# A change to a kernel

A Trainium2 kernel in raw Bass. Each change is traced through the code before it is run; then its result is given, and at the end why.

## The inputs

From the reference program:

~~~python
D_MODEL = 1024
BATCH = 1
SEQ = 256
DEPTH = 2
N_EVEN = (DEPTH + 1) // 2
N_ODD = DEPTH // 2
A_WIDTH = D_MODEL // 2
A_HEADS = 4
A_HEAD_DIM = A_WIDTH // A_HEADS
MLSTM_CHUNK = 128
CONV_WIDTH = 5
B_WIDTH = D_MODEL - A_WIDTH
B_GROUPS = 4
B_GROUP_DIM = B_WIDTH // B_GROUPS
SGU_CHUNK = 128
AB_IN = 4 * A_WIDTH + 4 * A_HEADS + 2 * B_WIDTH
C_HEADS = 16
C_NOPE = 64
C_ROPE = 32
C_V = 64
Q_LORA = 384
KV_LORA = 256
C_IN = Q_LORA + KV_LORA + C_ROPE
ROPE_BASE = 10000.0
Q_BLOCK = 128
D_FF = 4 * D_MODEL
EPS = 1e-6
DEPTH_2 = 1
N_HEADS = 16
HEAD_DIM = D_MODEL // N_HEADS
N_MIXERS = 2
CHUNK = 64
LEFT_CHUNKS = 8
BAND = (LEFT_CHUNKS + 1) * CHUNK
REL_CLIP = 128
N_REL = (CHUNK - 1) + REL_CLIP + 1
D_FF_2 = int(math.ceil(D_MODEL * 8 / 3 / 256) * 256)
N_A_LAYERS = (DEPTH_2 + N_MIXERS - 1) // N_MIXERS
RMS_EPS = 1e-6
_drawn_inputs = setup_inputs
def setup_inputs(seed=0):
    out = dict(first_inputs(seed))
    for name, value in second_inputs(seed + 1).items():
        if name != "x":
            out[name + "_2"] = value
    return out
def setup_inputs(seed=0):
    import zlib
    import numpy as np
    out = dict(_drawn_inputs(seed))
    spreads = {}
    factors = {'ab_norm': 2.903,
     'ab_head_g': 7.141,
     'ab_v_g': 7.022,
     'ab_bs': 7.614,
     'c_norm': 8.0,
     'c_q_g': 8.0,
     'c_kv_g': 8.0,
     'g_pre_mix_2': 3.263,
     'g_post_mix_2': 3.514,
     'g_pre_ffn_2': 3.67,
     'g_post_ffn_2': 4.847}
    for name, (base, spread) in spreads.items():
        noise = np.random.default_rng([zlib.crc32(name.encode()), seed]).standard_normal(out[name].shape)
        drawn = base * np.exp(spread * noise) if base else spread * noise
        out[name] = __import__('jax').numpy.asarray(drawn.astype(out[name].dtype))
    for name, factor in factors.items():
        out[name] = (out[name] * factor).astype(out[name].dtype)
    return out
~~~

## The kernel

This version passes the check below. Parts that the changes do not touch are left out, as marked.

~~~python
import math
from contextlib import ExitStack
import concourse.bass as bass
import numpy as np
from concourse import mybir
F32 = mybir.dt.float32
F32R = mybir.dt.float32r
I32 = mybir.dt.int32
ALU = mybir.AluOpType
ACT = mybir.ActivationFunctionType
AX = mybir.AxisListType
P = 128
D = 1024
KB = D // P
S = 256
TB = S // P
PIECE = 2048
RING = 3
EPS = 1e-6
NEG = -1.0e30
A_W, A_H, A_D, TAPS = 512, 4, 128, 5
# ... lines 22 to 31 left out
H2, HD2, CHUNK = 16, 64, 64
# ... lines 33 to 47 left out
P_QK2 = P_V2 + 4
P_O2 = P_QK2 + 8
P_GLU = P_O2 + 4
PIECES = P_GLU + 3 * GC
QK_ORDER = (0, 2, 1, 3)
T_AB, T_AMIX, T_FFN0, T_C, T_LAT, T_CMIX, T_FFN1, T_2, T_2MIX, T_GLU = range(10)
# ... lines 54 to 83 left out
PI_2 = float(np.float32(round((TWO_PI - PI_1) * 2 ** 20) / 2 ** 20))
# ... lines 85 to 87 left out
def build(nc, d, out):
    ctx = ExitStack()
    with ctx:
        def sb(name, shape, dt=F32):
            return ctx.enter_context(nc.sbuf_tensor(name, shape, dt))
        def sem(name):
            return ctx.enter_context(nc.semaphore(name))
# ... lines 95 to 103 left out
        g_act = sb("g_act", [P, 3, 2 * S])
# ... lines 105 to 160 left out
        decay = [g_act[:, :, :].rearrange("p u c -> p (u c)").rearrange("p (h c) -> p h c", h=A_H), ca(A_H, 3 * P)]
        score = g_mul[:, 0:2, :].rearrange("p u (b t) -> p u b t", b=4)
        ws_raw = g_act[:, 2, :].rearrange("p (g t) -> p g t", g=B_G)
# ... lines 164 to 208 left out
        def probT_of(h):
            return (g_act, g_mul)[h // 2 % 2][:, h % 2, :]
# ... lines 211 to 223 left out
        piece_used = sem("piece_used")
# ... lines 225 to 239 left out
        consts_ready = sem("consts_ready")
        pool_step = sem("pool_step")
        dve_step = sem("dve_step")
        act_step = sem("act_step")
        vecs_turned = sem("vecs_turned")
        cols_ready = sem("cols_ready")
        gw_hi_ready = sem("gw_hi_ready")
        gw_ready = sem("gw_ready")
        gw_zero = sem("gw_zero")
        rows_zero = sem("rows_zero")
        ss_act = sem("ss_act")
        ss_dve = sem("ss_dve")
        rstd_ready = sem("rstd_ready")
        x_ready = sem("x_ready")
        xn_ready = sem("xn_ready")
        turned = sem("turned")
        h_hi_ready = sem("h_hi_ready")
        h_lo_ready = sem("h_lo_ready")
        acc_part = sem("acc_part")
        gates_done = sem("gates_done")
        gate_abs = sem("gate_abs")
        gate_ln = sem("gate_ln")
        rows_ready = sem("rows_ready")
        cols_turned = sem("cols_turned")
        gcols_ready = sem("gcols_ready")
        evac_qk = sem("evac_qk")
        conv_done = sem("conv_done")
        conv_pool = sem("conv_pool")
        taps_ready = sem("taps_ready")
        silu_done = sem("silu_done")
        diag_ready = sem("diag_ready")
        row_spread = sem("row_spread")
        row_ready = sem("row_ready")
        gate_scaled = sem("gate_scaled")
        r_both_ready = sem("r_both_ready")
        evac_v = sem("evac_v")
        evac_oa = sem("evac_oa")
        evac_u = sem("evac_u")
        evac_vb = sem("evac_vb")
        vbn_ready = sem("vbn_ready")
        m_stored = sem("m_stored")
        m_spread = [sem(f"m_spread{back}") for back in range(2)]
        m_masked = sem("m_masked")
        w_ready = sem("w_ready")
        s_ready = sem("s_ready")
        g_ready = sem("g_ready")
        o_ready = sem("o_ready")
        unit_done = sem("unit_done")
        sgu_done = sem("sgu_done")
        sgu_read = sem("sgu_read")
        cin_half = sem("cin_half")
        rel_built = sem("rel_built")
        trig_in = sem("trig_in")
        trig_ready = sem("trig_ready")
        act_out = sem("act_out")
        mul_out = sem("mul_out")
        hid_in = sem("hid_in")
        gate_in = sem("gate_in")
        up_in = sem("up_in")
        up_half = sem("up_half")
        g_hi_ready = sem("g_hi_ready")
        g_lo_ready = sem("g_lo_ready")
        krr_ready = sem("krr_ready")
        krr_turned = sem("krr_turned")
        krT_ready = sem("krT_ready")
        kfT_rope = sem("kfT_rope")
        krr_zero = sem("krr_zero")
        evac_k = sem("evac_k")
        evac_k2 = sem("evac_k2")
        evac_vc = sem("evac_vc")
        evac_vc1 = sem("evac_vc1")
        evac_q = sem("evac_q")
        q_roped = sem("q_roped")
        qf_turned = sem("qf_turned")
        qf_ready = sem("qf_ready")
        qf_even = sem("qf_even")
        q_scaled = sem("q_scaled")
        latent_read = sem("latent_read")
        k_made = sem("k_made")
        at_s, at_max, at_exp, at_norm, at_pt, at_ptsb, at_pv = [
# ... lines 320 to 325 stand in the diff
        w_uv0 = 4 * A_W + 4 * A_H
        def rows_of(w, k0, k1):
            return w.rearrange("(k p) n -> p k n", p=P)[:, k0:k1, :]
        def cols_of(w, k0, k1, c0, c1):
            return w.rearrange("(k p) n -> p k n", p=P)[:, k0:k1, c0:c1]
        ab_w, c_w, qkv = d["ab_w_in"][0], d["c_w_in"][0], d["w_qkv_2"][0]
        SRC = {}
        for j in range(4):
            SRC[P_QK + j] = cols_of(ab_w, 0, KB, QK_ORDER[j] * CH, (QK_ORDER[j] + 1) * CH)
        for first, c0 in ((P_VA, 1024), (P_OA, 1536), (P_U, w_uv0), (P_VB, w_uv0 + B_W)):
            for j in range(2):
                half = 1 - j if first == P_OA else j
                SRC[first + j] = cols_of(ab_w, 4 * half, 4 * half + 4, c0, c0 + 512)
        for first, w in ((P_AOUT, d["ab_w_out"][0]), (P_COUT, d["c_w_out"][0]), (P_O2, d["w_o_2"][0])):
            for j in range(4):
                rows = PAIRS[T_AMIX][j] if first == P_AOUT else j
                SRC[first + j] = rows_of(w, 2 * rows, 2 * rows + 2)
        for j, (k0, k1) in enumerate(((0, 3), (3, 6), (6, 8))):
            SRC[P_CIN + j] = rows_of(c_w, k0, k1)
        for j in range(2):
            SRC[P_UKV + j] = cols_of(d["c_w_ukv"][0], 0, 2, j * 1024, (j + 1) * 1024)
        for j in range(3):
            SRC[P_UQ + j] = cols_of(d["c_w_uq"][0], 0, 3, j * 512, (j + 1) * 512)
        for j in range(8):
            c0 = (j % 2) * D + (j // 2) * CH
            SRC[P_QK2 + j] = cols_of(qkv, 0, KB, c0, c0 + CH)
        for n in range(2):
            for j in range(2):
                SRC[P_V2 + 2 * n + j] = cols_of(qkv, 4 * j, 4 * j + 4, 2 * D + n * 512, 2 * D + (n + 1) * 512)
        def width(n):
            if n in SRC:
                return SRC[n].shape[1] * SRC[n].shape[2]
            return PIECE
        def part(t, n, a):
            w = width(n)
            return t[:, n % RING, 0:w].rearrange("p (a b) -> p a b", a=a)
        def views(n, t, is_raw):
            w = t[:, n % RING, 0:width(n)]
            if not P_UKV <= n < P_UKV + 2:
                return [w]
            if is_raw:
                w = w.rearrange("p (k h v e) -> p v k h e", k=2, h=8, v=2)
            else:
                w = w.rearrange("p (k v h e) -> p v k h e", k=2, h=8, v=2)
            return [w[:, 0], w[:, 1]]
        def t_base(t):
            return sum(T_BANKS[:t])
        def turned_base(t):
            return sum(T_BANKS[s] for s in range(t) if s not in DIRECT)
        def mix_part(t, q, h, g):
            if t == T_2MIX and q < 3:
                return g[:, q, :].rearrange("p (k s) -> p k s", k=2)
            return h[:, 2 * q:2 * q + 2, :]
        def bank(b, n=1):
            return psum[:, b:b + n, :].rearrange("p b c -> p (b c)")
        def blocks(b):
            return psum[:, b, :].rearrange("p (k s) -> p k s", k=2)
        def hidden_banks(c_mod):
            return 4 + 2 * (c_mod % 2)
        def sums_of(b):
            return psum[:, b:b + 2, :].rearrange("p f (u t) -> p f t u", u=2)
        def col(name, i):
            c = VEC[name] + i
            return cols[:, c:c + 1]
        def gain(t, k):
            if t == T_AB:
                return col("ab_norm", k)
            if t == T_AMIX:
                return col("ab_head_g", k) if k < 4 else None
            if t == T_FFN0:
                return col("ffn_norm", k)
            if t == T_C:
                return col("c_norm", k)
            if t == T_LAT:
                return col("c_q_g", k) if k < 3 else col("c_kv_g", k - 3)
            if t == T_FFN1:
                return col("ffn_norm", 8 + k)
            if t == T_2:
                return gain2[:, k:k + 1]
            if t == T_GLU:
# ... lines 406 to 420 left out
        def _(sp):
            def load(n, slot, src, wide=PIECE, a=None):
                if not (isinstance(n, int) and n < RING):
                    sp.wait_ge(lo_ready, n - RING + 1)
                dst = raw[:, slot, 0:wide].rearrange("p (a b) -> p a b", a=a)
                sp.dma_start(dst, src).then_inc(arrived[slot], 16)
# ... lines 427 to 492 left out
        def _(pool):
# ... lines 494 to 507 left out
            def rms(name):
# ... lines 509 to 513 left out
                step(pool.tensor_scalar(msq[:, c0:c0 + n], ssq[:, c0:c0 + n], 1.0 / w, EPS, ALU.mult, ALU.add))
# ... lines 515 to 519 left out
            for i in range(HALF):
                ins = pool.memset(freq[:, i:i + 1], float(np.float32(10000.0) ** np.float32(-i / HALF)))
            ins.then_inc(consts_ready, 1)
            def conv(j):
                pool.wait_ge(taps_ready, j + 1)
                dst = qk_conv[:, 2 * QK_ORDER[j] + 1, :]
                for t in range(1, TAPS):
                    ins = pool.tensor_tensor(dst, dst, taps[:, j % 2, (t - 1) * S:t * S], ALU.add)
# ... lines 528 to 569 left out
            for tb in range(TB):
# ... lines 571 to 574 left out
                pool.tensor_scalar(q_scale[:, tb:tb + 1], rstd[:, cq:cq + 1], float(C_QK) ** -0.5, rstd[:, c:c + 1],
# ... lines 576 to 591 left out
            def rms_halves(name, i):
                c0, _, w = JOBS[name]
                pool.wait_ge(ss_act, SS_ACT.index(f"{name}h") + 1)
                step(pool.tensor_scalar(msq_h[:, i:i + 1], ssq_h[:, i:i + 1], 1.0 / w, EPS, ALU.mult, ALU.add))
                pool.wait_ge(ss_act, SS_ACT.index(name) + 1)
                step(pool.tensor_scalar(msq[:, c0:c0 + 1], ssq[:, c0:c0 + 1], 1.0 / w, msq_h[:, i:i + 1],
                                        ALU.mult, ALU.add))
# ... lines 599 to 607 left out
        def _(act):
# ... lines 609 to 613 left out
            def hi(n):
# ... lines 615 to 619 left out
                for dst, src in zip(views(n, w_hi, False), views(n, raw, True)):
                    ins = act.activation(dst, src, ACT.Copy)
# ... lines 622 to 650 left out
            def squares(src, c, scale=1.0, to=ssq):
# ... lines 652 to 654 left out
                act.activation(junk[:, 0:src.shape[-1]], src, ACT.Square, scale=scale,
# ... lines 656 to 700 left out
            def conv_taps(j):
# ... lines 702 to 705 left out
                for t in range(TAPS):
                    dst = taps[:, j % 2, (t - 1) * S:t * S] if t else qk_conv[:, b, :]
                    ins = act.activation(dst, qk_pad[:, b, t:t + S], ACT.Copy, scale=col("ab_conv", 8 * t + b))
# ... lines 709 to 889 left out
            turn(T_2)
# ... lines 891 to 918 left out
            for j in range(8):
# ... lines 920 to 927 left out
                if j < 7:
                    hi(P_QK2 + j + RING)
# ... lines 930 to 973 left out
            def silu_glu(c, r):
                act.wait_ge(gate_scaled, c + 1)
                act.activation(g_act[:, r, :], g_act[:, r, :], ACT.Silu).then_inc(act_out, 1)
# ... lines 977 to 1011 left out
        def _(dve):
# ... lines 1013 to 1017 left out
            def lo(n):
                if n >= PIECES:
                    return
                dve.wait_ge(hi_ready, n + 1)
                for dst, src, high in zip(views(n, w_lo, False), views(n, raw, True), views(n, w_hi, False)):
                    ins = dve.tensor_tensor(dst, src, high, ALU.subtract)
                ins.then_inc(lo_ready, 1)
# ... lines 1025 to 1052 left out
            def residual(stage, last, tb, half, jobs=None):
# ... lines 1054 to 1060 left out
                dve.scalar_tensor_tensor(out=xh, in0=bank(2 * tb + half), scalar=rs(jobs[tb]) if jobs else 1.0,
                                         in1=xh, op0=ALU.mult, op1=ALU.add).then_inc(x_ready, 1)
# ... lines 1063 to 1117 left out
            step(dve.tensor_scalar(fg, fg, gb_col[0:ROWS, 1:2], None, ALU.add))
            dve.scalar_tensor_tensor(out=g_abs[0:ROWS, :], in0=fg, scalar=-1.0, in1=fg, op0=ALU.mult, op1=ALU.max)\
                .then_inc(gate_abs, 1)
            lo(2)
# ... lines 1122 to 1129 left out
            step(dve.tensor_tensor_scan(cumf[fore, :], one[fore, :], f_row[fore, :], 0.0, ALU.mult, ALU.add))
            step(dve.tensor_tensor_scan(cumf[back_, ::-1], one[back_, :], f_row[back_, ::-1], 0.0, ALU.mult, ALU.add))
            step(dve.scalar_tensor_tensor(out=a_row[0:ROWS, :], in0=i_row[0:ROWS, :], scalar=gb_col[0:ROWS, 0:1],
                                          in1=cumf[0:ROWS, :], op0=ALU.add, op1=ALU.subtract))
# ... lines 1134 to 1136 left out
            dve.tensor_tensor(mt_row[0:ROWS, :], cumf[0:ROWS, :], m_row[0:ROWS, :], ALU.add).then_inc(rows_ready, 1)
# ... lines 1138 to 1144 left out
            def conv(j):
                b = 2 * QK_ORDER[j]
                for t in range(TAPS):
                    dst, src, w = qk_conv[:, b, :], qk_pad[:, b, t:t + S], col("ab_conv", 8 * t + b)
                    if t == 0:
                        ins = dve.tensor_scalar(dst, src, w, None, ALU.mult)
                    else:
                        ins = dve.scalar_tensor_tensor(out=dst, in0=src, scalar=w, in1=dst,
                                                       op0=ALU.mult, op1=ALU.add)
# ... lines 1154 to 1157 left out
            lo(3)
            qk_out(1)
            lo(4)
            conv(0)
            qk_out(2)
            lo(5)
            conv(1)
            qk_out(3)
            lo(6)
            lo(7)
            conv(2)
            lo(8)
            conv(3)
            def weigh(u):
# ... lines 1172 to 1174 left out
                src = bank(2 + h % 2)
                w = decay[back][:, h, :]
                dst = score[:, u % 2, :, :].rearrange("p b t -> p (b t)")
                for c0, c1, w0 in [((0, 256, 0), (384, 512, 256)), ((0, 128, 0), (256, 512, 128))][back]:
                    ins = dve.scalar_tensor_tensor(out=dst[:, c0:c1], in0=src[:, c0:c1], scalar=float(A_D) ** -0.5,
                                                   in1=w[:, w0:w0 + c1 - c0], op0=ALU.mult, op1=ALU.mult)
                ins.then_inc(g_ready, 1)
            def unit_out(u):
# ... lines 1183 to 1190 left out
                for tb in range(TB):
                    dst = hsum[:, tb, h * A_D:(h + 1) * A_D]
                    if back:
                        ins = dve.scalar_tensor_tensor(out=dst, in0=o[:, tb, 0:A_D], scalar=dinv[:, tb:tb + 1],
                                                       in1=dst, op0=ALU.mult, op1=ALU.add)
                    else:
                        ins = dve.tensor_scalar(dst, o[:, tb, 0:A_D], dinv[:, tb:tb + 1], None, ALU.mult)
# ... lines 1198 to 1201 left out
            def vb_squares():
# ... lines 1203 to 1206 left out
                dve.tensor_reduce(ssq[:, c0:c0 + 8], sq_g, AX.X, ALU.add).then_inc(ss_dve, 1)
            def sgu_gate():
                dve.wait_ge(evac_u, 2)
                for g in range(B_G):
                    dve.wait_ge(sgu_done, g // 2 + 1)
                    ins = dve.scalar_tensor_tensor(
                        out=xn[:, :, A_W + g * 128:A_W + (g + 1) * 128],
                        in0=bank(6, 2)[:, g * S:(g + 1) * S].rearrange("p (n c) -> p n c", n=TB),
                        scalar=col("ab_bs", g), in1=u_act[:, :, g * 128:(g + 1) * 128], op0=ALU.add, op1=ALU.mult)
# ... lines 1216 to 1219 left out
            lo(P_VB + RING)
            for u in range(2 * A_H):
# ... lines 1222 to 1226 left out
                if u == 2:
                    lo(P_VB + 1 + RING)
                if u == 4:
                    lo(P_U + RING)
                if u == 5:
                    lo(P_U + 1 + RING)
# ... lines 1233 to 1239 left out
            dve.tensor_reduce(ssq[:, c1:c1 + 8], sq_g, AX.X, ALU.add).then_inc(ss_dve, 1)
            lo(P_OA + RING)
# ... lines 1242 to 1246 left out
            lo(P_OA + 1 + RING)
            turn(T_AMIX, 2, 4)
            lo(P_AOUT + RING)
# ... lines 1250 to 1257 left out
            def angles():
# ... lines 1259 to 1263 left out
                step(dve.tensor_scalar(turns[:, :, :], ang[:, :, :], 1.0 / TWO_PI, ROUND, ALU.mult, ALU.add))
                step(dve.tensor_scalar(turns[:, :, :], turns[:, :, :], -ROUND, None, ALU.add))
                for c in (PI_1, PI_2, PI_3):
                    step(dve.scalar_tensor_tensor(out=ang[:, :, :], in0=turns[:, :, :], scalar=-c, in1=ang[:, :, :],
                                                  op0=ALU.mult, op1=ALU.add))
                step(dve.tensor_scalar(ang2[:, 1, :, :], ang[:, :, :], PI_IN, -PI_IN, ALU.min, ALU.max))
                step(dve.tensor_scalar(ang[:, :, :], ang[:, :, :], math.pi / 2, None, ALU.add))
                step(dve.tensor_scalar(turns[:, :, :], ang[:, :, :], math.pi, -TWO_PI, ALU.is_gt, ALU.mult))
                step(dve.tensor_tensor(ang[:, :, :], ang[:, :, :], turns[:, :, :], ALU.add))
                dve.tensor_scalar(ang2[:, 0, :, :], ang[:, :, :], PI_IN, -PI_IN, ALU.min, ALU.max).then_inc(trig_in, 1)
            lo(P_FFN0)
            seam(0, P_AOUT + 3, T_FFN0)
            def ffn(first, hb, t_next, jobs, stage, between=None):
                lo(first + RING - 1)
# ... lines 1278 to 1282 left out
                def hidden(c, n_w1):
                    r = c % 3
                    dve.wait_ge(piece_used, n_w1 + 1)
                    if c == 0:
                        ins = dve.tensor_copy(g_act[:, r, :], bank(0))
                    else:
                        ins = dve.tensor_reduce(g_act[:, r, :].rearrange("p (f t) -> p f t", f=2),
                                                sums_of(hidden_banks(c)), AX.X, ALU.add)
                    ins.then_inc(hid_in, 1)
                    dve.wait_ge(hid_in, hb + c + 1)
                    dve.scalar_tensor_tensor(out=g_mul[:, r, :], in0=g_act[:, r, :], scalar=0.0, in1=g_act[:, r, :],
# ... lines 1294 to 1296 left out
                lo(first + RING)
                for c in range(1, FC):
                    n = first + 2 * c - 1
                    hidden(c, n)
                    lo(n + RING)
                    if c < FC - 1:
                        lo(n + 1 + RING)
# ... lines 1304 to 1308 left out
            lo(P_CIN - 1 + RING)
            def rope(first, second, out_lo, out_hi, cos, sin, t):
# ... lines 1311 to 1315 left out
                return dve.tensor_tensor(out_hi, t[2], t[3], ALU.add)
# ... lines 1317 to 1336 left out
            lo(P_CIN + RING)
# ... lines 1338 to 1348 left out
            lo(P_CIN + 1 + RING)
# ... lines 1350 to 1354 left out
            lo(P_CIN + 2 + RING)
            lo(P_UQ + RING)
            turn_latent_kv()
            lo(P_UQ + 1 + RING)
# ... lines 1359 to 1363 left out
                     qv[:, tb, :, C_NOPE:C_NOPE + HALF], qv[:, tb, :, C_NOPE + HALF:],
                     cs[0][:, tb], cs[1][:, tb], [t[:, tb] for t in rp]).then_inc(q_roped, 1)
            def k_out(j):
                dve.wait_ge(evac_k, j + 1)
                dve.tensor_copy(kfT[0:C_NOPE, 8 * j + 1:8 * j + 8:2, :],
                                bank((6, 2)[j], 2)[C_NOPE:P, :].rearrange("p (h t) -> p h t", h=4)).then_inc(evac_k2, 1)
            def qf_out(n):
                dve.wait_ge(qf_turned, n + 1)
                dve.tensor_copy(qfT[0:C_QK, 2 * n:2 * n + 2, :],
                                bank(QF_BANKS[n])[0:C_QK, :].rearrange("p (h t) -> p h t", h=2))\
                    .then_inc(qf_even, 1)
            dve.wait_ge(piece_used, P_UKV + 1)
            for half in range(TB):
                ins = dve.tensor_copy(v_tok[:, half, 0:512], bank(half))
            ins.then_inc(evac_vc, 1)
            k_out(0)
            qf_out(0)
            lo_quarter(P_COUT, 0)
            k_out(1)
            lo_quarter(P_COUT, 1)
            def mix_lo(t, q, b):
                dve.wait_ge(h_hi_ready, t_base(t) + q + 1)
                dve.tensor_tensor(mix_part(t, q, h_lo, g_lo), blocks(b), mix_part(t, q, h_hi, g_hi), ALU.subtract)\
                    .then_inc(h_lo_ready, 1)
            def head_max(h):
                dve.wait_ge(at_s[0], h + 1)
                dve.tensor_reduce(nmax[:, :, h], bank(6 + h % 2).rearrange("p (q k) -> p q k", q=2), AX.X, ALU.max,
                                  negate=True).then_inc(at_max[0], 1)
            def normalise(h, layer, sums, inv, parts):
                dve.wait_ge(at_exp[layer], h + 1)
                step(dve.reciprocal(inv[:, :, h:h + 1], sums[:, :, h:h + 1]))
                for qb, part in enumerate(parts):
                    ins = dve.tensor_scalar(part, part, inv[:, qb, h:h + 1], None, ALU.mult)
                ins.then_inc(at_norm[layer], 1)
            for i in range(C_H + 1):
                if i < C_H:
                    head_max(i)
                if i >= 1:
                    h = i - 1
                    normalise(h, 0, psm, pinv, [prob[:, h % 3, qb * S:(qb + 1) * S] for qb in range(2)])
                if i in QF_STEPS and QF_STEPS[i] % 2 == 0:
                    qf_out(QF_STEPS[i])
                if i % 4 == 3 and i >= 7:
                    mix_lo(T_CMIX, (i - 7) // 4, 4 + (i - 7) // 4 % 2)
                if i in (5, 6):
                    lo_quarter(P_COUT, i - 3)
                if 7 <= i < 15:
                    lo_quarter(P_COUT + 1 + (i - 7) // 4, (i - 7) % 4)
            mix_lo(T_CMIX, 3, 5)
            for j in range(2):
                lo(P_COUT + j + RING)
            seam(2, P_COUT + 3, T_FFN1)
            ffn(P_FFN1, FC, T_2, ("ffn10", "ffn11"), 3)
            lo(P_V2 + RING - 1)
            dve.wait_ge(rows2_loaded, 48)
            for tb in range(TB):
                rs_wait(f"fin{tb}")
                for half in range(2):
                    cs = slice(half * 512, (half + 1) * 512)
                    dve.scalar_tensor_tensor(out=x[:, tb, cs], in0=x[:, tb, cs], scalar=rs(f"fin{tb}"),
                                             in1=fin_row[:, cs], op0=ALU.mult, op1=ALU.mult).then_inc(x_ready, 1)
            rs_wait("pre1")
            c0, c1 = JOBS["fin0"][0], JOBS["pre0"][0]
            dve.tensor_tensor(r_both[:, :], rstd[:, c0:c0 + TB], rstd[:, c1:c1 + TB], ALU.mult)\
                .then_inc(r_both_ready, 1)
            dve.wait_ge(r_both_ready, 1)
            diagonal([r_both[:, tb:tb + 1] for tb in range(TB)])
            for j in range(4):
                lo(P_V2 + j + RING)
            dve.wait_ge(bias_ready, 1)
            dve.wait_ge(row_ready, 2)
            def bias_max(h):
                dve.wait_ge(at_s[1], h + 1)
                if h >= 2:
                    dve.wait_ge(at_exp[1], h - 1)
                for qb, (c0, c1, last) in enumerate(((0, P, P - 1), (P, 3 * P, S - 1))):
                    ins = dve.tensor_tensor_reduce(s2[:, h % 2, c0:c1], bank(2 + h % 2)[:, c0:c1],
                                                   bias2[:, h, last::-1], -1.0, -NEG, ALU.add, ALU.min,
                                                   nmax2[:, qb, h:h + 1])
                ins.then_inc(at_max[1], 1)
# ... lines 1444 to 1464 stand in the diff
                bias_max(2 * p + 1)
                normalise2(2 * p)
                normalise2(2 * p + 1)
            lo(P_O2 + 2)
            mix_lo(T_2MIX, 2, OUT2[2])
            mix_lo(T_2MIX, 3, OUT2[3])
            lo(P_O2 + RING)
            def add_normed(tb, job):
                rs_wait(job)
                for half in range(2):
                    cs = slice(half * 512, (half + 1) * 512)
                    dve.scalar_tensor_tensor(out=x[:, tb, cs], in0=xn[:, tb, cs], scalar=rs(job),
                                             in1=x[:, tb, cs], op0=ALU.mult, op1=ALU.add).then_inc(x_ready, 1)
            def post_norm_0(job, pre, row):
                dve.wait_ge(ss_act, SS_ACT.index(job) + 1)
                step(dve.scalar_tensor_tensor(out=xn[:, 0, :], in0=bank(0, 2), scalar=pre,
                                              in1=row, op0=ALU.mult, op1=ALU.mult))
                add_normed(0, job)
            def weigh_1(job, pre, row, half):
                dve.wait_ge(ss_act, SS_ACT.index(job + ("h", "")[half]) + 1)
                cs = slice(half * 512, (half + 1) * 512)
                return dve.scalar_tensor_tensor(out=xn[:, 1, cs], in0=bank(2 + half), scalar=pre,
                                                in1=row[:, cs], op0=ALU.mult, op1=ALU.mult)
            def turn_glu(tb):
                for q in range(KB // 2):
                    dve.wait_ge(h_hi_ready, t_base(T_GLU) + tb * KB // 2 + q + 1)
                    for k in (2 * q, 2 * q + 1):
                        at = (k % 2) * S + tb * P
                        ins = dve.scalar_tensor_tensor(
                            out=h_lo[:, k, tb * P:(tb + 1) * P], in0=bank(4 + q)[:, at:at + P], scalar=gain(T_GLU, k),
                            in1=h_hi[:, k, tb * P:(tb + 1) * P], op0=ALU.mult, op1=ALU.subtract)
                    ins.then_inc(h_lo_ready, 1)
            post_norm_0("pm0", 1.0, pm_row)
            lo(P_GLU)
            weigh_1("pm1", 1.0, pm_row, 0)
            turn_glu(0)
            step(weigh_1("pm1", 1.0, pm_row, 1))
            add_normed(1, "pm1")
            turn_glu(1)
            lo(P_GLU + 1)
            rs_wait("glu1")
            diagonal([rs("glu0"), rs("glu1")])
            lo(P_GLU + RING - 1)
            hb, first = 2 * FC, P_GLU
            def in_blocks(t):
                return t.rearrange("p (f t) -> p f t", f=2)
            def glu_first():
                dve.wait_ge(piece_used, first + 1)
                dve.tensor_tensor(in_blocks(g_act[:, 0, :]), in_blocks(bank(0)),
                                  r_row[:, :].unsqueeze(1).to_broadcast([P, 2, S]), ALU.mult).then_inc(gate_scaled, 1)
            def mul_plain(c, n_up):
                dve.wait_ge(act_out, c + 1)
                dve.wait_ge(piece_used, n_up + 1)
                dve.tensor_tensor(g_mul[:, c % 2, :], g_act[:, c % 2, :], bank(6), ALU.mult).then_inc(mul_out, 1)
            def mul_block(r, f, n_up):
                if f == 0:
                    dve.wait_ge(up_half, 1)
                else:
                    dve.wait_ge(piece_used, n_up + 1)
                cs = slice(f * S, (f + 1) * S)
                dve.tensor_reduce(g_mul[:, r, cs], sums_of(6)[:, f], AX.X, ALU.add).then_inc(up_in, 1)
                dve.wait_ge(up_in, GC - 1 + f)
                if f == 0:
                    dve.wait_ge(act_out, GC)
                dve.tensor_tensor(g_mul[:, r, cs], g_act[:, r, cs], g_mul[:, r, cs], ALU.mult).then_inc(mul_out, 1)
            def lo_block(r, f):
                cs = slice(f * S, (f + 1) * S)
                dve.wait_ge(g_hi_ready, hb + GC + f)
                dve.tensor_tensor(g_lo[:, r, cs], g_mul[:, r, cs], g_hi[:, r, cs], ALU.subtract)\
                    .then_inc(g_lo_ready, 1)
            def glu_scale(c, r, n_gate):
                gate = in_blocks(g_act[:, r, :])
                dve.wait_ge(piece_used, n_gate + 1)
                dve.tensor_reduce(gate, sums_of(4), AX.X, ALU.add).then_inc(gate_in, 1)
                dve.wait_ge(gate_in, c)
                dve.tensor_tensor(gate, gate, r_row[:, :].unsqueeze(1).to_broadcast([P, 2, S]), ALU.mult)\
                    .then_inc(gate_scaled, 1)
            def glu_mul(c, r, n_up):
                dve.wait_ge(piece_used, n_up + 1)
                dve.tensor_reduce(in_blocks(g_mul[:, r, :]), sums_of(6), AX.X, ALU.add).then_inc(up_in, 1)
                dve.wait_ge(up_in, c)
                dve.wait_ge(act_out, c + 1)
                dve.tensor_tensor(g_mul[:, r, :], g_act[:, r, :], g_mul[:, r, :], ALU.mult).then_inc(mul_out, 1)
# ... lines 1548 to 1552 left out
            lo(first + RING)
            mul_plain(0, first + 1)
            glu_lo(0, 0)
            lo(first + 1 + RING)
            def glu_chunk(c, j, i):
                n = first + 2 + 3 * j
                r = (j + 1) % 2
                ahead = lo if isinstance(i, int) else lo_loop
# ... lines 1561 to 1586 left out
        def _(pe):
            def product(dst, stat, mov, first, last, shared=False):
                pe.matmul(dst, stat[0], mov[0], start=first, stop=False, skip_group_check=shared)
                pe.matmul(dst, stat[0], mov[1], start=False, stop=False, skip_group_check=shared)
                return pe.matmul(dst, stat[1], mov[0], start=False, stop=last, skip_group_check=shared)
# ... lines 1592 to 1631 left out
            def high_terms(dst, stat, mov, first, shared=False):
                pe.matmul(dst, stat[0], mov[0], start=first, stop=False, skip_group_check=shared)
                pe.matmul(dst, stat[0], mov[1], start=False, stop=False, skip_group_check=shared)
            def low_term(dst, stat, mov, last, shared=False):
                return pe.matmul(dst, stat[1], mov[0], start=False, stop=last, skip_group_check=shared)
            def stationary_slice(slot, t, b, i, between=None, first_use=False):
                wh = w_hi[:, slot, :].rearrange("p (k c) -> p k c", k=KB)
                wl = w_lo[:, slot, :].rearrange("p (k c) -> p k c", k=KB)
                f = i // 2
                for k in range((i % 2) * KB // 2, (i % 2 + 1) * KB // 2):
                    if first_use and f == 0 and k % 2 == 0:
                        h_wait(t, k)
                    ins = product(bank(b)[:, f * S:(f + 1) * S],
                                  (wh[:, k, f * P:(f + 1) * P], wl[:, k, f * P:(f + 1) * P]),
                                  h_block(k), k == 0, k == KB - 1)
                    if i == 3 and k == KB - 1:
                        ins.then_inc(piece_used, 1)
                    if between:
                        between(k)
            def stationary(slot, t, b, first_use=False):
                for i in range(4):
                    stationary_slice(slot, t, b, i, first_use=first_use)
            def stationary_both(slot, b, half_done=None):
                wh = w_hi[:, slot, :].rearrange("p (k c) -> p k c", k=KB)
                wl = w_lo[:, slot, :].rearrange("p (k c) -> p k c", k=KB)
                for f in range(2):
                    cs = slice(f * P, (f + 1) * P)
                    for k in range(KB):
                        pe.matmul(bank(b + f), wh[:, k, cs], h_both[:, k, :, :].rearrange("p u s -> p (u s)"),
                                  start=k == 0, stop=False, skip_group_check=True)
                    for k in range(KB):
                        ins = pe.matmul(bank(b + f)[:, 0:S], wl[:, k, cs], h_hi[:, k, :],
                                        start=False, stop=k == KB - 1, skip_group_check=True)
                    if f == 0 and half_done is not None:
                        ins.then_inc(half_done, 1)
                ins.then_inc(piece_used, 1)
# ... lines 1668 to 1901 left out
            def ffn(first, hb, t, x_at, x_next):
                split(first)
                stationary_seam(first % RING, t, 0, x_at)
                def chunk(c, j, i):
# ... lines 1906 to 1909 left out
                    stationary_both(n % RING, hidden_banks(j + 1))
# ... lines 1911 to 2084 left out
                    return
                j, q = (i - 9) // 4, (i - 9) % 4
                if q == 0:
                    mixed_wait(P_COUT, T_CMIX, j)
                if i == 9:
                    qf_wait(6)
                if i == 11:
                    qf_wait(7)
                if j < 2:
                    c_out(j, 0, q // 2, (q % 2,))
                else:
                    c_out(j, 0, q)
            for i in range(C_H + 3):
                if i < C_H:
                    c_scores(i)
                c_fill(i)
                if 0 <= i - 2 < C_H:
                    c_turn(i - 2)
                if 0 <= i - 3 < C_H:
                    c_pv(i - 3)
                c_late(i)
            for j in range(3):
                c_out(j, 1, 0)
                c_out(j, 1, 1).then_inc(piece_used, 1)
            mixed_wait(P_COUT, T_CMIX, 3)
            out_seam(mixed(T_CMIX, 3), (P_COUT + 3) % RING, X_AT["ffn1"])
            ffn(P_FFN1, FC, T_FFN1, X_AT["ffn1"], X_AT["fin"])
            for i in range(4):
                moving_slice(P_V2, 0, (0, 1), i, T_2)
                if i == 1:
                    turn_late(X_AT["fin"])
            for i in range(4):
                moving_slice(P_V2, 1, (0, 1), i, T_2)
            for j in range(2):
                for i in range(4):
                    moving_slice(P_V2 + 2, j, (2, 3), i)
                    if j == 1 and i == 0:
                        spread_row(1, 5)
            def scores2(p):
                if p % 2 == 0:
                    pe.wait_ge(evac_qk2, p + 2)
                if p == 0:
                    pe.wait_ge(evac_v2, 4)
                else:
                    pe.wait_ge(at_max[1], 2 * p)
                for qb, (c0, c1) in enumerate(((0, P), (P, 3 * P))):
                    for g in range(2):
                        rows = slice(HD2 * g, HD2 * (g + 1))
                        ins = pe.matmul(bank(2 + g)[:, c0:c1], qT2[rows, p, qb * P:(qb + 1) * P],
                                        kT2[rows, p, 0:c1 - c0], start=True, stop=True)
                        if qb:
                            ins.then_inc(at_s[1], 1)
            def turn2(p):
                for h in (2 * p, 2 * p + 1):
                    pe.wait_ge(at_norm[1], h + 1)
                    if p >= 1:
                        pe.wait_ge(at_ptsb[1], h - 1)
                    for b in range(3):
                        ins = pe.transpose(bank(4 + h % 2)[:, b * P:(b + 1) * P],
                                           prob2[:, h % 4, b * P:(b + 1) * P], ident[:, :])
                    ins.then_inc(at_pt[1], 1)
            def pv2(p):
                pe.wait_ge(at_ptsb[1], 2 * p + 2)
                if p >= 4 and p % 2 == 0:
                    pe.wait_ge(evac_qk2, 7 + (p - 4) // 2)
                c0 = (p % 2) * S
                heads = [(h, psum[HD2 * (h % 2):HD2 * (h % 2 + 1), OUT2[p // 2], c0:c0 + S])
                         for h in (2 * p, 2 * p + 1)]
                for h, out_h in heads:
                    pe.matmul(out_h, v2[:, 0, h * HD2:(h + 1) * HD2], probT_of(h)[:, 0:S], start=True, stop=False)
                for h, out_h in heads:
                    pe.matmul(out_h[:, P:S], v2[:, 1, h * HD2:(h + 1) * HD2], probT_of(h)[:, S:3 * P],
                              start=False, stop=True).then_inc(at_pv[1], 1)
            def begin2(p):
                if p < H2 // 2:
                    scores2(p)
                if p >= 2:
                    pv2(p - 2)
            def end2(p):
                if 1 <= p <= H2 // 2:
# ... lines 2165 to 2177 stand in the diff
            def o2_block(j, tb):
                for h in range(2):
                    ins = o2_cols(j, tb, h)
                return ins
            begin2(6)
            end2(6)
            mixed_wait(P_O2, T_2MIX, 0)
            o2_cols(0, 0, 0)
            scores2(7)
            h_wait(T_2MIX, 2)
            o2_cols(0, 0, 1)
            pv2(5)
            end2(7)
            pe.wait_ge(at_max[1], H2)
            o2_cols(0, 1, 0)
            pv2(6)
            end2(8)
            o2_cols(0, 1, 1).then_inc(piece_used, 1)
            pv2(7)
            mixed_wait(P_O2, T_2MIX, 1)
            o2_block(1, 0)
            mixed_wait(P_O2, T_2MIX, 2)
            o2_block(2, 0)
            mixed_wait(P_O2, T_2MIX, 3)
            o2_block(3, 0).then_inc(acc_part, 1)
            o2_block(1, 1).then_inc(piece_used, 1)
            o2_cols(2, 1, 0)
            o2_cols(3, 1, 0).then_inc(acc_part, 1)
            def turn_glu(tb):
                for g in range(2):
                    pe.wait_ge(x_ready, X_AT["glu"] + 2 * tb + g + 1)
                    for k in range(4 * g, 4 * g + 4):
                        at = (k % 2) * S + tb * P
                        ins = pe.transpose(bank(4 + k // 2)[:, at:at + P], x[:, tb, k * P:(k + 1) * P], ident[:, :])
                        if k % 2:
                            ins.then_inc(turned, 1)
            turn_glu(0)
            for j in (2, 3):
                o2_cols(j, 1, 1).then_inc(piece_used, 1)
            warm(10, 1)
            turn_glu(1)
            split(P_GLU)
            wh = w_hi[:, P_GLU % RING, :].rearrange("p (k c) -> p k c", k=KB)
            wl = w_lo[:, P_GLU % RING, :].rearrange("p (k c) -> p k c", k=KB)
            for q in range(KB // 2):
                pe.wait_ge(h_lo_ready, t_base(T_GLU) + KB // 2 + q + 1)
                for f in range(2):
                    for k in (2 * q, 2 * q + 1):
                        ins = product(bank(0)[:, f * S:(f + 1) * S],
                                      (wh[:, k, f * P:(f + 1) * P], wl[:, k, f * P:(f + 1) * P]),
                                      h_block(k), k == 0 and f == 0, k == KB - 1, True)
            ins.then_inc(piece_used, 1)
            hb, first = 2 * FC, P_GLU
            def gate_up(c, r, n0, i):
                if isinstance(c, int) and c == 0:
                    split(n0 + 1)
                    for q in range(4):
                        stationary_slice((n0 + 1) % RING, T_GLU, 6, q)
                        if q == 1:
                            spread_row(2, 2)
                    return
                split(n0 + 6 * i)
                pe.wait_ge(gate_scaled, c)
                stationary_both(n0 % RING, 4)
                split(n0 + 1 + 6 * i)
                pe.wait_ge(mul_out, hb + c)
                stationary_both((n0 + 1) % RING, 6, up_half if isinstance(c, int) and c == GC - 1 else None)
            def glu_of(r):
                return lambda k, tb: (g_hi[:, r, k * S + tb * P:k * S + (tb + 1) * P],
                                      g_lo[:, r, k * S + tb * P:k * S + (tb + 1) * P])
            def glu_wait(c, n):
                split(n)
                pe.wait_ge(g_lo_ready, hb + c + 1)
            gate_up(0, 0, first, 0)
            def glu_chunk(c, j, i):
                n = first + 2 + 3 * j
                gate_up(c + 1, (j + 1) % 2, n, i)
                glu_wait(c, n + 2 + 6 * i)
                out_piece(glu_of(j % 2), (n + 2) % RING, isinstance(c, int) and c == 0)
            for j in range(2):
# ... lines 2258 to 2286 left out
~~~

## The check

Each version is built for the chip and then run in the instruction-level simulator with its race detector on. The run must end, and the outputs must be finite and agree with the reference within bounds. A version can fail by a data race, a semaphore race, a deadlock, NaN or inf, wrong values, a read of memory that it has not written, or a refusal by the build. The simulator fills memory that was never written with NaN and refuses most reads of bytes that still belong to an earlier tile. The race detector takes semaphore waits and drains, with what follows from them, as order. Queue order serves between TensorE's matmuls and transposes, except in the row-tile case below; on another engine it does not order a compute instruction's write after an earlier compute instruction's read, whatever the distance. It also counts as data races, when nothing orders them, two engines on one PSUM bank and 32-partition quadrant, reads included; two matmuls from different row tiles of one tiling mode into one bank and quadrant; and two Pool instructions in which different Q7 cores both read or both write the same 16 partitions, the cores being counted from each operand's start partition. A wait on an engine's compute instruction covers its earlier compute instructions. Most reads of SBUF or PSUM bytes last written under another tensor's name are refused, padding included.

## Change 1, to the kernel above

~~~diff
--- before.py
+++ after.py
@@ -320,6 +320,7 @@
             [sem(f"{n}{i}") for i in range(2)]
             for n in ("scores", "maxed", "exped", "normed", "pturned", "pcopied", "pv")]
         evac_qk2 = sem("evac_qk2")
+        qk2_summed = sem("qk2_summed")
         evac_v2 = sem("evac_v2")
         bias_ready = sem("bias_ready")
         w_in = d["ab_w_in"][0].rearrange("(k p) n -> p k n", p=P)
@@ -1444,21 +1445,31 @@
             def normalise2(h):
                 normalise(h, 1, psm2, pinv2, [prob2[:, h % 4, 0:P], prob2[:, h % 4, P:3 * P]])
             for j in range(8):
-                if j >= 2:
+                if j == 7:
                     bias_max(2 * j - 4)
                     bias_max(2 * j - 3)
                 dve.wait_ge(piece_used, P_QK2 + j + 1)
                 dst = (kT2 if j % 2 else qT2)[:, 2 * (j // 2):2 * (j // 2) + 2, :]
-                dve.scalar_tensor_tensor(out=dst, in0=bank(6 + j % 2).rearrange("p (b t) -> p b t", b=2),
-                                         scalar=1.0 if j % 2 else float(HD2) ** -0.5,
+                src = bank(7).rearrange("p (b t) -> p b t", b=2)
+                if j < 7:
+                    src = g_act[:, 2, :].rearrange("p (b t) -> p b t", b=2)
+                    if j >= 1:
+                        dve.wait_ge(evac_qk2, j)
+                    dve.tensor_reduce(src, sums_of(6), AX.X, ALU.add).then_inc(qk2_summed, 1)
+                    dve.wait_ge(qk2_summed, j + 1)
+                dve.scalar_tensor_tensor(out=dst, in0=src, scalar=1.0 if j % 2 else float(HD2) ** -0.5,
                                          in1=r_row[:, :].unsqueeze(1).to_broadcast([P, 2, S]),
                                          op0=ALU.mult, op1=ALU.mult).then_inc(evac_qk2, 1)
+                if 2 <= j < 7:
+                    bias_max(2 * j - 4)
+                    bias_max(2 * j - 3)
+                    lo(P_QK2 + j + RING)
                 if j >= 2:
                     normalise2(2 * j - 4)
                     normalise2(2 * j - 3)
                 if j in (5, 7):
                     mix_lo(T_2MIX, (j - 5) // 2, OUT2[(j - 5) // 2])
-                if j < 7:
+                if j < 2:
                     lo(P_QK2 + j + RING)
             for p in range(6, H2 // 2):
                 bias_max(2 * p)
@@ -2165,13 +2176,19 @@
                     turn2(p - 1)
             for j in range(8):
                 split(P_QK2 + j)
-                if j >= 2:
-                    pe.wait_ge(evac_qk2, j - 1)
+                if j >= 1:
+                    pe.wait_ge(qk2_summed, j)
+                if j < 7:
+                    stationary_both((P_QK2 + j) % RING, 6)
+                    if j >= 2:
+                        begin2(j - 2)
+                        end2(j - 2)
+                    continue
                 for i in range(4):
-                    stationary_slice((P_QK2 + j) % RING, T_2, 6 + j % 2, i)
-                    if j >= 2 and i == 1:
+                    stationary_slice((P_QK2 + j) % RING, T_2, 7, i)
+                    if i == 1:
                         begin2(j - 2)
-                    if j >= 2 and i == 3:
+                    if i == 3:
                         end2(j - 2)
             def o2_cols(j, tb, h):
                 return out_cols(mixed(T_2MIX, j), (P_O2 + j) % RING, tb, h, j == 0, j == 3)
~~~

### Trace

1. The diff, hunk by hunk.
 - Semaphores: a new `qk2_summed`.
 - DVE loop over j = 0..7: for j < 7 a reduce of banks 6 and 7 into `g_act[:, 2, :]`, then the scaled write into `qT2`/`kT2`. `bias_max` and `lo` move after that write for 2 <= j < 7; j = 7 keeps the old order, from bank 7.
 - PE loop: pieces 0..6 use `stationary_both(..., 6)` (banks 6, 7) with `begin2`/`end2` afterwards; piece 7 uses `stationary_slice` into bank 7. The wait becomes `qk2_summed >= j` for j >= 1.

2. Arithmetic of the new product. For f = 0, 1, `stationary_both` multiplies `wh[:, k, cs]` by `h_both[:, k]` flattened (hi and lo, 512 columns) into `bank(6 + f)`, then adds `wl` times `h_hi` into columns 0:256. `sums_of(6)` is `p f t u` with u the two 256-column halves, and the reduce over X sums them. That gives wh·hi + wl·hi + wh·lo, the three terms of `product`. f lands as the block index, as in `(b t)`. The output view is [128, 2, 256], matching the reduced shape, and the scale and `r_row` factor are unchanged. Values agree.

3. Does accumulation survive the flags? The k = 0 matmul starts each full 512-column bank, so it clears and then sets all columns; later ones add. The f = 1 group starts in bank 7, a different bank. For piece 7, f = 0 and f = 1 share bank 7, but the f = 0 group ends at i = 1 before f = 1 starts, so clearing its bits does no harm. The Trainium skill's PSUM page states that a start clears bits and not data.

4. Are banks 6 and 7 free when written?
 - j = 0: bank 7 is now written one piece earlier. Its nearest visible earlier users are FFN1's `hidden_banks` (4..7), whose reads by DVE feed the hidden values that PE consumed. The turn banks of T_2 are in omitted lines, but the V2 products consume every turned block behind the turn's readers.
 - j = 1: PE waits `qk2_summed >= 1`, incremented by the reduce that read both banks of piece 0.
 - j = 4: the wait is 4, the reduce of piece 3.
 - j = 7: the wait is 7, the reduce of piece 6; then only bank 7 is written.
 No engine pair meets in banks 6 or 7 here, because DVE's reduce waits `piece_used` from the last matmul of f = 1, which covers both banks.

5. Can `pv2` meet these banks? `OUT2` is defined in omitted lines. `pv2(4)` waits `evac_qk2 >= 7`, `pv2(6)` waits 8: the old evacuations of bank 6 (piece 6) and bank 7 (piece 7). So the printed waits fit output banks 6 and 7 for p = 4..5 and 6..7. Now `pv2(4)` runs in `begin2(6)`, after the loop. Piece 6 was summed before its evacuation, count 7, and piece 7 never touches bank 6. Bank 7 is read last by the j = 7 evacuation, count 8. This closes, and explains the special case of piece 7. During the loop `pv2(0..3)` had to avoid 6 and 7 already, as the old pieces alternated there.

6. Is `g_act[:, 2, :]` free? `probT_of` uses `h % 2`, so slots 0 and 1 only, in `g_act` or `g_mul`. `decay[0]` and `ws_raw` belong to the first mixer. FFN1's slot 2 was read by DVE's own `g_mul` instruction. That read was followed by `mul_out`, hi and lo splits and PE use, and DVE has since waited on results derived from them. GLU writes slots 0 and 1. Any further alias in the omitted view lines does not appear on the printed page.

7. Same-engine hazards. Read after write: `dve.wait_ge(qk2_summed, j + 1)` stands between the reduce and the scaled write. Write after read: for j >= 1 `dve.wait_ge(evac_qk2, j)` waits for the preceding scaled write; at j = 3 the count is 3 from pieces 0..2. The bytes are written under `g_act` and read under `g_act`. DVE may read PSUM, with one PSUM input in the reduce; the scaled write has two SBUF inputs on the same start partition. fp32 destinations are ordinary SBUF.

8. Deadlock, first trips. PE 0 and 1 need `lo` of P_QK2 and +1, and `qk2_summed` 1 from DVE 0. DVE 0 and 1 keep `lo` at the end. PE 2: `qk2_summed >= 2` comes from DVE 1. Then `scores2(0)` waits `evac_qk2 >= 2`, given by DVE 1. DVE 2 sums piece 2, evacuates, then `bias_max(0)` waits `at_s >= 1` from `scores2(0)`. No cycle.

9. Middle and last trips. At PE 5, `scores2(3)` waits `at_max >= 6`, and DVE 4 has done heads 4 and 5. `pv2(1)` needs copies of heads 2 and 3, turned at PE 4. `turn2(2)` needs normalised heads 4 and 5, from DVE 4. At PE 6, `scores2(4)` waits `evac_qk2 >= 6` from DVE 5 and `at_max >= 8` from DVE 5. At PE 7, `scores2(5)` needs `at_max >= 10` from DVE 6. DVE 7 runs `bias_max(10)`, whose `at_s` comes from PE 7's i = 1, before its wait for piece 7. After it, `scores2(6)` waits 8 evacuations and 12 maxima, both from DVE 7. All run forward.

10. Does moving `lo(P_QK2 + j + RING)` ahead of `normalise2` block? It needs ACT's `hi` of that piece, placed in ACT's trip j. From DVE trip j, ACT's exponentials for heads 2j-4 and 2j-3 need only `bias_max`, which still precedes `lo`. Copies of heads up to 2j-5 depend on DVE trip j-1. An ACT wait on head 2j-4's or 2j-3's normalisation ahead of `hi` would cycle. That transpose is issued at PE trip j+1, and its copy is first needed by PE trip j+2. Lines 920 to 927 are omitted, so this stays the residual risk.

11. Is the `w_lo` slot free for the moved `lo`? Piece j+3 shares slot j % 3 with piece j, and DVE has waited `piece_used` for piece j. `lo_ready` order is kept: j = 2..6 in sequence.

12. `h_both` is rewritten by the T_2MIX parts with q = 3 only, after `pv2(7)`, behind PE's QK2 reads. `qk2_summed` has one incrementing engine and rising waits, so no semaphore race.

13. Weighing: the riskiest new access is PE's rewrite of banks 6 and 7 for the next piece, closed by `pe.wait_ge(qk2_summed, j)`. The scratch slot is closed by the `evac_qk2` wait. What remains is the order in ACT's omitted loop and unseen aliases. The forecast is a pass.

Verdict before the run: it passes the check (chance of passing: 82 in 100).

### Result

The version passed the check. It also gave the right result on a Trainium2 chip.

## Why change 1 passed

A near version failed with a data race:

~~~text
RaceCondition: Single-core race (core 0)
WRITE(g_act) without proper synchronization with prior op READ(g_act) which is DVE instruction #533, but this WRITE is only synchronized with DVE instructions through #532.
Prior Instruction I-2614 : DVE TensorScalarPtr wait:S[qk2_summed]>=1 out=[dt.float32@arena_set:[[16640, 128], [1, 512]]] in=[dt.float32@g_act_set+1024:[[1536, 128], [1, 512]], 0.125, dt.float32@r_row_set:[[256, 128], [0, 2], [1, 256]]] op0=AluOpType.mult reverse0=False op1=AluOpType.mult reverse1=False apply_transpose=False is_tensor_scalar_addr=False is_scalar_tensor_tensor=True is_tensor_tensor_scan=False negate_second_output=False  update:S[evac_qk2]++1
[cut]
~~~

From that version to this one:

~~~diff
--- before.py
+++ after.py
@@ -1454,4 +1454,6 @@
                 if j < 7:
                     src = g_act[:, 2, :].rearrange("p (b t) -> p b t", b=2)
+                    if j >= 1:
+                        dve.wait_ge(evac_qk2, j)
                     dve.tensor_reduce(src, sums_of(6), AX.X, ALU.add).then_inc(qk2_summed, 1)
                     dve.wait_ge(qk2_summed, j + 1)
~~~

The place where this could most easily have broken is the single scratch slot `g_act[:, 2, :]`. Every trip with j < 7 writes it by `tensor_reduce` and reads it by the scaled `scalar_tensor_tensor`, so the reduce of trip j overwrites what the scaled write of trip j-1 reads. Both run on DVE, and by the check's stated rule queue order there does not order a write after an earlier read. The line that keeps it right is `dve.wait_ge(evac_qk2, j)` under `if j >= 1`: the scaled write increments `evac_qk2` once per trip, so the value j means that trips 0 to j-1 have finished reading.

The near version lacks exactly these two lines. Its message names the prior READ(g_act) as I-2614, a `TensorScalarPtr` that waits `S[qk2_summed]>=1`, multiplies by 0.125 and updates `evac_qk2`: the scaled write of trip 0. The later WRITE(g_act) is cut off; it is likely the reduce of trip 1. It was synchronised only through DVE instruction #532, one short of the read at #533. The wait on `qk2_summed` orders the reduce before the read of the same trip, not the read before the next reduce.

PE's reuse of banks 6 and 7 is held by `pe.wait_ge(qk2_summed, j)`.

The trace in hindsight. The forecast was right. Step 7 decided it: it named the write after read on the scratch slot and `dve.wait_ge(evac_qk2, j)`, with the count 3 at j = 3 from trips 0, 1 and 2.

Step 5 is right that `pv2(4)` runs in `begin2(6)`, after the loop, since `begin2(j - 2)` at j = 7 reaches only `begin2(5)`; its "for p = 4..5 and 6..7" placement of output banks is an inference from the printed waits, as `OUT2` is not printed.

Steps 4, 6 and 10 rested partly on left-out lines: the T_2 turn banks, other aliases of `g_act`, and ACT's order around `hi(P_QK2 + j + RING)`. The pass settles these doubts for the simulator, and the right result on the chip agrees.

Step 13 ranked the PE rewrite above the scratch slot; the near version failed at the slot.

To carry over. When a change makes a loop reuse one scratch tile on VectorE, check that a wait that covers the previous trip's read (such as on a semaphore raised by it or by a later compute instruction of that engine), or an explicit drain, comes before the next trip's write; the wait between write and read inside a trip does not cover it.
